# A change to a kernel

A Trainium2 kernel in raw Bass. Each change is traced through the code before it is run; then its result is given, and at the end why.

## The inputs

From the reference program:

~~~python
D_MODEL = 1024
BATCH = 1
SEQ = 256
DEPTH = 4
N_MIXERS = 3
GRID_W = 64
D_FF = 2816
NORM_EPS = 1e-6
HG_HEADS = 8
HG_DK = D_MODEL // HG_HEADS
HG_DV = D_MODEL // HG_HEADS
HG_CHUNK = 16
NA_HEADS = 16
NA_HEAD_DIM = D_MODEL // NA_HEADS
NA_WIN_R = 8
NA_WIN_C = 16
MLA_HEADS = 16
MLA_Q_LORA = 768
MLA_KV_LORA = 256
MLA_NOPE = 64
MLA_ROPE = 32
MLA_V = 64
ROPE_THETA = 10000.0
Q_BLOCK = 128
N_A = (DEPTH + 2) // 3
N_B = (DEPTH + 1) // 3
N_C = DEPTH // 3
NEG_INF = -1e30
DEPTH_2 = 2
HEAD_DIM = 64
CONV_CH = 256
CONV_K = 31
SC_CH = 256
SC_K = 3
SWA_Q_HEADS = 4
SWA_KV_HEADS = 2
WINDOW = 128
BLOCK = 128
FOX_HEADS = 4
N_BUCKETS = 32
MAX_DISTANCE = 128
N_BRANCH = 4
EPS = 1e-6
NEG_INF_2 = -1e30
SWA_COLS = (SWA_Q_HEADS + 2 * SWA_KV_HEADS) * HEAD_DIM
FOX_COLS = 3 * FOX_HEADS * HEAD_DIM + FOX_HEADS
SPLITS = tuple(int(s) for s in np.cumsum(_SIZES)[:-1])
IN_COLS = int(sum(_SIZES))
_drawn_inputs = setup_inputs
def setup_inputs(seed=0):
    out = dict(first_inputs(seed))
    for name, value in second_inputs(seed + 1).items():
        if name != "x":
            out[name + "_2"] = value
    return out
def setup_inputs(seed=0):
    import zlib
    import numpy as np
    out = dict(_drawn_inputs(seed))
    spreads = {}
    factors = {'na_q_norm': 8.0,
     'na_k_norm': 8.0,
     'mla_q_a_norm': 8.0,
     'mla_kv_a_norm': 8.0,
     'mla_q_norm': 8.0,
     'mla_k_norm': 8.0,
     'conf_dw_b_2': 4.549,
     'conf_ln_g_2': 45.752,
     'conf_ln_b_2': 113.125,
     'swa_q_norm_2': 50.442,
     'swa_k_norm_2': 56.626,
     'swa_sink_2': 200.0,
     'fox_q_norm_2': 54.164,
     'fox_k_norm_2': 58.955,
     'ffn2_norm_2': 12.257,
     'rel_bias_2': 49.096,
     'ffn1_norm_2': 8.0,
     'b_forget_2': 28.056,
     'mix_norm_2': 2.68}
    for name, (base, spread) in spreads.items():
        noise = np.random.default_rng([zlib.crc32(name.encode()), seed]).standard_normal(out[name].shape)
        drawn = base * np.exp(spread * noise) if base else spread * noise
        out[name] = __import__('jax').numpy.asarray(drawn.astype(out[name].dtype))
    for name, factor in factors.items():
        out[name] = (out[name] * factor).astype(out[name].dtype)
    return out
~~~

## The kernel

This version passes the check below. Parts that the changes do not touch are left out, as marked.

~~~python
from contextlib import ExitStack
import numpy as np
import concourse.bass as bass
from concourse import mybir
F32 = mybir.dt.float32
F32R = mybir.dt.float32r
BF16 = mybir.dt.bfloat16
U8 = mybir.dt.uint8
ACT = mybir.ActivationFunctionType
ALU = mybir.AluOpType
AX_X = mybir.AxisListType.X
P = 128
T = 256
# ... lines 14 to 67 left out
PARAMS = {}
def _params():
    at = 0
    for name, width in (
        [(f"norm{l}_{s}", KC) for l in range(LAYERS_1 + LAYERS_2) for s in range(3)]
# ... lines 73 to 83 left out
CONSTS = {}
# ... lines 85 to 103 left out
def build(nc, W, PRM, CST, START, RPB, XIN, OUT, TOE_ROWS, TOE):
    ctx = ExitStack()
    with ctx:
        def sb(name, shape, dt=F32):
            return ctx.enter_context(nc.sbuf_tensor(name, shape, dt))
        def sem(name):
            return ctx.enter_context(nc.semaphore(name))
# ... lines 111 to 136 left out
        zero16 = sb("zero16", [1, 4 * P], BF16)
# ... lines 138 to 140 left out
        prod = [ctx.enter_context(nc.psum_tensor(f"prod{i}", [P, 2, T], F32)) for i in range(2)]
        stat = [ctx.enter_context(nc.psum_tensor(f"stat{i}", [P, 2, T], F32)) for i in range(2)]
# ... lines 143 to 202 left out
        pv_done = sem("pv_done")
        ot_high = sem("ot_high")
# ... lines 205 to 209 left out
        def par(name, i=0, n=1, p=P):
            a, _ = PARAMS[name]
# ... lines 212 to 283 left out
        def _(sp):
# ... lines 285 to 328 left out
        def _(pe):
# ... lines 330 to 343 left out
            def bank():
# ... lines 345 to 348 left out
                return prod[n % 2]
            def stat_bank():
# ... lines 351 to 354 left out
                return stat[n % 2]
            def zero(out):
                nc.tensor.matmul(out[:, :, :], zero16[:, 0:P], zero16[:, 0:2 * T], start=True, stop=True, skip_group_check=True)
            def chunks(out, s, rhs, n_chunks=2, k_chunks=KC, first=0, wait=None):
                if wait is not None:
                    zero(out)
                    for k in range(k_chunks):
                        pe.wait_ge(wait, c.up(wait))
                        for n in range(n_chunks):
                            last = three(out[:, n, :], tile_of(s, first + n * k_chunks + k), rhs(k), False, True,
                                         skip_group_check=True)
# ... lines 366 to 422 left out
            def project_tokens(s, n_slabs, cols, k_per_slab):
                out = [bank() for _ in range(TT)]
# ... lines 425 to 429 left out
                        for tt in range(TT):
                            tok = slice(tt * P, (tt + 1) * P)
                            w = (high[:, (s + j) % HIGH, i * cols:(i + 1) * cols], low[:, (s + j) % LOW, i * cols:(i + 1) * cols])
                            last = three(out[tt][:, :, :].rearrange("p a t -> p (a t)")[:, 0:cols],
                                         (xh[:, kk, tok], xl[:, kk, tok]), w, kk == 0, kk == KC - 1)
                    last.then_inc(slab_done, 1)
                    k += len(ks)
            def value_part(out, s, part):
                slab_in(s)
                for i in range(4):
                    k = 4 * part + i
                    for tt, tok in enumerate(slice(t * P, (t + 1) * P) for t in range(TT)):
                        w = (high[:, s % HIGH, i * 2 * T:(i + 1) * 2 * T], low[:, s % LOW, i * 2 * T:(i + 1) * 2 * T])
                        last = three(out[tt][:, :, :].rearrange("p a t -> p (a t)"), (xh[:, k, tok], xl[:, k, tok]), w,
                                     k == 0, k == KC - 1)
                last.then_inc(slab_done, 1)
            def ffn(s0, low_early):
                def gate(out, s):
                    return chunks(out, s, operand)
                def down(s, f, final=False):
                    for n in range(KC):
                        for k in range(2):
                            last = three(acc[n // 2][:, n % 2, :], tile_of(s, 2 * n + k),
                                         (hidh[:, f % 2, k, :], hidl[:, f % 2, k, :]), False, True, skip_group_check=True)
                        if final and n % 2 and n < KC - 1:
                            last.then_inc(pair_done, 1)
                    return last
                base, hids = n_prod[0], c.now(hid_ready)
                assert base % 2 == 0
                opening(s0, low_early)
                if s0 == 0:
                    pe.wait_ge(toe_rows_done, 1)
                for bank_of_sums in acc:
                    zero(bank_of_sums)
                with pe.Fori(0, (FI - 1) // 2) as i:
                    for u in range(2):
                        s = s0 + 2 + 3 * u
                        pe.wait_ge(low_ready, i * TURN + (s + 1))
                        pe.wait_ge(evac, i * 4 + (base + 2 * u + 1))
                        gate(prod[0], s).then_inc(slab_done, 1)
                        pe.wait_ge(low_ready, i * TURN + (s + 2))
                        pe.wait_ge(evac, i * 4 + (base + 2 * u + 2))
                        gate(prod[1], s + 1).then_inc(slab_done, 1)
                        pe.wait_ge(low_ready, i * TURN + (s + 3))
                        pe.wait_ge(hid_ready, i * 2 + (hids + u + 1))
                        down(s + 2, u).then_inc(slab_done, 1)
                n_prod[0] += 2 * (FI - 1)
                slab_in(s0 + FFN_SLABS - 1)
                pe.wait_ge(hid_ready, c.up(hid_ready, FI))
                down(s0 + FFN_SLABS - 1, FI - 1, final=True).then_inc(slab_done, 1)
            def out_projection(s):
                for j in range(4):
                    project(s + j, mixed)
            def attention(kind, heads, scores, values):
                probs, probsT = buffers[kind]
                pairs = heads // 2
                pe.wait_ge(evac, n_prod[0])
                exps = c.now(exp_done)
                c.up(exp_done, heads)
                for i in range(pairs + 3):
                    if i < pairs:
                        if i >= 2:
                            pe.wait_ge(exp_done, exps + 2 * (i - 1))
                        terms = len(scores(2 * i, 0))
                        for tt in range(TT):
                            for n in range(terms):
                                for u in range(2):
                                    lhs, rhs = scores(2 * i + u, tt)[n]
                                    last = nc.tensor.matmul(acc[2 * (i % 2) + u][:, tt, :], lhs, rhs, start=(n == 0),
                                                            stop=(n == terms - 1))
                                    if tt == TT - 1 and n == terms - 1:
                                        last.then_inc(s_done, 1)
                    if i >= 3:
                        pair = i - 3
                        if pair >= 2:
                            pe.wait_ge(ot_ready, ot_base + pair - 1)
                        pe.wait_ge(pt_ready, c.up(pt_ready, 2))
                        for kt in range(TT):
                            for u in range(2):
                                last = nc.tensor.matmul(stat[pair % 2][half64(u), 0, :], values(2 * pair + u, kt), probsT[u][:, kt, :],
# ... lines 510 to 515 stand in the diff
                                for tt in range(TT):
                                    last = nc.tensor.transpose(prod[u][:, kt, tt * P:(tt + 1) * P],
                                                               probs[(2 * (i - 2) + u) % 4][:, tt, kt * P:(kt + 1) * P], ident)
                            last.then_inc(t_done, 1)
            def hg(s):
                opening(s, False)
                for j in range(2, 7):
                    project(s + j)
                b_grown, b_taken, b_copied, b_out = (c.now(x) for x in (tree_ready, tree_taken, copied, mix_taken))
                def sums(name):
                    n = TREE_STEP[name]
                    if n >= 2:
                        kind, g = TREE_STEPS[n - 2]
                        if (kind, g) in COPIES:
                            pe.wait_ge(copied, b_copied + COPIES[kind, g])
                        elif kind == "out":
                            pe.wait_ge(mix_taken, b_out + g + 1)
                        else:
                            pe.wait_ge(tree_taken, b_taken + 7 * g + kind + 1)
                    return acc[2 * (n % 2):2 * (n % 2) + 2]
                def heads_of(g):
                    return [(h, h - g * GROUP) for h in range(g * GROUP, (g + 1) * GROUP)]
                def toks():
                    return [slice(tt * P, (tt + 1) * P) for tt in range(TT)]
                def own_tokens(g):
                    pe.wait_ge(tree_ready, b_grown + GROWN["own", g])
                    out = sums(("own", g))
                    for h, i in heads_of(g):
                        for tok in toks():
                            last = nc.tensor.matmul(out[i // 2][:, i % 2, tok], hg_ks[:, h, tok], hg_q[:, h, tok], start=True, stop=True)
                    last.then_inc(tree_done, 1)
                def level(n, g):
                    half = HALVES[n]
                    if n:
                        pe.wait_ge(keys_ready, c.up(keys_ready))
                    out = sums((n, g))
                    for h, i in heads_of(g):
                        for tok in toks():
                            o = out[i // 2][:, i % 2, tok]
                            if n:
                                last = nc.tensor.matmul(o, hg_km[:, h, tok], sides(hg_qy[:, h, tok], half), start=True, stop=True)
                                continue
                            o4 = o.rearrange("p (b two l) -> p b two l", two=2, l=half)
                            for keys, queries, side in ((hg_kg, hg_qf, 1), (hg_kx, hg_qy, 0)):
                                q4 = queries[:, h, tok].rearrange("p (b two l) -> p b two l", two=2, l=half)
                                last = nc.tensor.matmul(o4[:, :, side, :], keys[:, h, tok], q4[:, :, side, :],
                                                        start=True, stop=True, skip_group_check=True)
                    last.then_inc(tree_done, 1)
                def across(g):
                    lo, hi = toks()
                    pe.wait_ge(tree_ready, b_grown + GROWN[6, g])
                    out = sums(("across", g))
                    for h, i in heads_of(g):
                        nc.tensor.matmul(out[i // 2][:, i % 2, hi], hg_kg[:, h, lo], hg_qf[:, h, hi], start=True, stop=True)
                        last = nc.tensor.matmul(out[i // 2][:, i % 2, lo], hg_kx[:, h, hi], hg_qy[:, h, lo], start=True, stop=True)
                    last.then_inc(tree_done, 1)
                def outputs(g):
                    out = sums(("out", g))
                    for h, i in heads_of(g):
                        for tt, tok in enumerate(toks()):
                            o = out[i // 2][:, i % 2, tok]
                            nc.tensor.matmul(o, hg_v[:, tt, h * P:(h + 1) * P], hg_ad[:, h, tok], start=True, stop=False)
                            last = nc.tensor.matmul(o, hg_v[:, 1 - tt, h * P:(h + 1) * P], hg_ao[:, h, tok], start=False, stop=True)
                    last.then_inc(tree_done, 1)
                def output_sums(g):
                    b = stat_bank()
                    for j in range(2):
                        pe.wait_ge(sq_ready, c.up(sq_ready))
                        for i in range(2):
                            at = 2 * j + i
                            last = nc.tensor.matmul(b[0:32, 0, :], con("whole", 6 - 2 * at, 32), hg_sq[:, GROUP * g + at, :],
                                                    start=(at == 0), stop=(at == 3))
                    last.then_inc(stat_done, 1)
                    return (n_stat[0] - 1) % 2
                def output_spread(q):
                    pe.wait_ge(root_ready, c.up(root_ready))
                    for j in range(2):
                        b = bank()
                        spread(q, [(2 * j + i, b[:, i, :]) for i in range(2)])
                own_tokens(0)
# ... lines 596 to 600 left out
                out = [bank() for _ in range(TT)]
# ... lines 602 to 607 left out
                out = [bank() for _ in range(TT)]
# ... lines 609 to 639 left out
            def spread(q, chunks_out):
                for chunk, out in chunks_out:
                    g, at = chunk // 4, chunk % 4
                    a, _ = CONSTS["spread"]
# ... lines 644 to 650 left out
            def na(s):
# ... lines 652 to 666 left out
                out = [bank() for _ in range(TT)]
# ... lines 668 to 671 left out
                out = [bank() for _ in range(TT)]
# ... lines 673 to 742 left out
            def branches(s):
# ... lines 744 to 778 left out
                def outputs(i):
# ... lines 780 to 782 left out
                    for kt in range(TT):
                        for u in range(2):
                            last = nc.tensor.matmul(stat[i % 2][half64(u), 0, :], br_values(2 * i + u, kt), probsT[u][:, kt, :],
# ... lines 786 to 859 left out
        def _(act):
# ... lines 861 to 933 left out
            def attention(heads, kind):
# ... lines 935 to 937 left out
                for i in range(pairs + 3):
                    for u in range(2):
                        h = 2 * i + u
                        if 2 <= i < pairs + 2:
                            act.wait_ge(t_done, c.up(t_done))
                            nc.scalar.activation(probsT[u], prod[u][:, :, :], ACT.Copy).then_inc(pt_ready, 1)
# ... lines 944 to 950 left out
                    if i >= 3:
                        act.wait_ge(pv_done, c.up(pv_done))
                        nc.scalar.activation(oh[:, i - 3, :], stat[(i - 3) % 2][:, 0, :], ACT.Copy).then_inc(ot_high, 1)
# ... lines 954 to 1084 left out
            def branches(s, gain, l):
# ... lines 1086 to 1124 left out
                def output_high(i):
                    act.wait_ge(pv_done, c.up(pv_done))
                    nc.scalar.activation(oh[:, i, :], stat[i % 2][:, 0, :], ACT.Copy).then_inc(ot_high, 1)
# ... lines 1128 to 1216 left out
        def _(dve):
# ... lines 1218 to 1227 left out
            def product(s=None):
# ... lines 1229 to 1234 left out
                return prod[n % 2]
# ... lines 1236 to 1250 left out
            def variance(width, n, factor=1.0, rows=P):
# ... lines 1252 to 1254 left out
                v.tensor_scalar(var[0:rows, q, 0:width], stat[q][0:rows, :, :].rearrange("p a t -> p (a t)")[:, 0:width],
# ... lines 1256 to 1302 left out
            def columns():
# ... lines 1304 to 1306 left out
                own(v.tensor_copy(rstdT[:, :], stat[q][:, 0, 0:TT]), var_ready)
# ... lines 1308 to 1325 left out
            def ffn(s0, gain, low_early, between=None):
# ... lines 1327 to 1350 left out
                with dve.Fori(0, (FI - 1) // 2) as i:
                    for u in range(2):
# ... lines 1353 to 1356 left out
                        v.tensor_tensor(gs[:, :, :], prod[0][:, :, :], over(rstd[:, :], 2), ALU.mult).then_inc(evac, 1)
# ... lines 1358 to 1364 left out
                        v.tensor_tensor(hid[:, :, :], prod[1][:, :, :], sg[:, :, :], ALU.mult).then_inc(evac, 1)
# ... lines 1366 to 1391 left out
            def attention(heads, kind, scale=None, bias=None):
                probs, _ = buffers[kind]
# ... lines 1394 to 1420 left out
            def low_out(pair):
                dve.wait_ge(ot_high, c.up(ot_high))
                v.tensor_tensor(ol[:, pair, :], stat[pair % 2][:, 0, :], oh[:, pair, :].bitcast(F32), ALU.subtract).then_inc(ot_ready, 1)
# ... lines 1424 to 1428 left out
            def hg(s, which, gain):
# ... lines 1430 to 1503 left out
                def normed_outputs(g):
                    for i in range(2):
# ... lines 1506 to 1508 left out
                        y = prod[n_prod[0] % 2]
# ... lines 1510 to 1580 left out
            def mla(s, gain):
# ... lines 1582 to 1608 left out
                def rotation(src, dst, n):
                    dve.wait_ge(rot_done, c.up(rot_done))
                    b = prod[n_prod[0] % 2]
# ... lines 1612 to 1644 left out
            def branches(s, l, gain):
# ... lines 1646 to 1673 left out
                probs, _ = buffers["branches"]
# ... lines 1675 to 1797 left out
                for i in range(2):
                    last = v.scalar_tensor_tensor(br_conv[:, i, :], stat[q][:, 0, :], -1.0 / (2 * P), br_conv[:, i, :], ALU.mult, ALU.add)
# ... lines 1800 to 1826 left out
            own(v.memset(zero16[:, :], 0.0), zeros_ready)
# ... lines 1828 to 1874 left out
        def _(pool):
# ... lines 1876 to 1993 left out
def layout(z):
# ... lines 1995 to 2003 left out
    for layer, (s1, sm, s2) in enumerate(STAGES):
        l2 = layer - LAYERS_1
        if l2 < 0:
            for i, name in enumerate(("ffn1_norm", "mix_norm", "ffn2_norm")):
                put(f"norm{layer}_{i}", by_chunk(z[name][layer]))
# ... lines 2009 to 2011 left out
        else:
            for i, name in enumerate(("ffn1_norm_2", "mix_norm_2", "ffn2_norm_2")):
                put(f"norm{layer}_{i}", by_chunk(z[name][l2]))
# ... lines 2015 to 2112 left out
~~~

## The check

Each version is built for the chip and then run in the instruction-level simulator with its race detector on. The run must end, and the outputs must be finite and agree with the reference within bounds. A version can fail by a data race, a semaphore race, a deadlock, NaN or inf, wrong values, a read of memory that it has not written, or a refusal by the build. The simulator fills memory that was never written with NaN and refuses most reads of bytes that still belong to an earlier tile.

## Change 1, to the kernel above

~~~diff
--- before.py
+++ after.py
@@ -510,6 +510,8 @@
                                                         start=(kt == 0), stop=(kt == TT - 1))
                         last.then_inc(pv_done, 1)
                     if 2 <= i < pairs + 2:
+                        for _ in range(8):
+                            nc.tensor.matmul(prod[0][:, 0, :], zero16[:, 0:P], zero16[:, 0:T], start=True, stop=True, skip_group_check=True)
                         for u in range(2):
                             pe.wait_ge(p_ready, c.up(p_ready))
                             for kt in range(TT):
~~~

### Trace

1. One hunk, in the PE `attention` loop under `if 2 <= i < pairs + 2:`. It adds eight matmuls before `for u in range(2): pe.wait_ge(p_ready, ...)`. They write PSUM `prod[0][:, 0, :]`, read SBUF `zero16[:, 0:P]` and `zero16[:, 0:T]`, use `start=True, stop=True`, and carry no wait and no increment. Semaphores nearby: `p_ready`, `pt_ready`, `t_done`, `evac`, `pv_done`.

2. Are the operands legal? `zero16` is `[1, 4 * P]` bf16, 512 columns; the slices are 128 and 256 wide, both in bounds. K = 1, M = 128, N = 256. The output is 128 partitions × 256 fp32 = 1 KiB, the first half of the 2 KiB bank of `prod[0]` (`[P, 2, T]` fp32). The Trainium skill, "PSUM — Partial Sum Buffer", limits one matmul output to one bank; 1 KiB fits. No new allocation.

3. Is `zero16` written first? VectorE runs `own(v.memset(zero16[:, :], 0.0), zeros_ready)`. The PE wait on `zeros_ready` lies in lines left out. The PE already reads all 512 columns in `zero(bank_of_sums)` in `ffn`, so the hunk reads no bytes beyond that existing read.

4. Counts: the hunk calls neither `c.up` nor `then_inc`, and `last` is not reassigned by it. Every wait target keeps its value, so no semaphore race or wait cycle is added.

5. Who else touches `prod[0]` inside `attention`? The PE transposes write `prod[u][:, kt, tt * P:(tt + 1) * P]`, then `last.then_inc(t_done, 1)`. ScalarE does `act.wait_ge(t_done, c.up(t_done))` and then `nc.scalar.activation(probsT[u], prod[u][:, :, :], ACT.Copy).then_inc(pt_ready, 1)`. That copy reads the whole bank, including `[:, 0, :]`. Could the zero matmuls of trip i overwrite `prod[0]` while ScalarE still copies the transposes of trip i − 1?

6. The loop by hand for 16 heads: pairs = 8, i = 0..10, hunk active for i = 2..9. Counts are relative to entry.
 - i = 0, 1: scores into `acc` only; hunk skipped.
 - i = 2: the `if i >= 3` block is skipped, and no copy of this call exists yet. Zero matmuls, then transposes; `t_done` reaches 2. ScalarE copies u = 0, 1, taking `pt_ready` to 2.
 - i = 3: `pe.wait_ge(pt_ready, c.up(pt_ready, 2))` waits for 2, taking `c.up(x, 2)` as returning the raised count; its body is left out. PV matmuls follow, then the zero matmuls. Both copies of trip 2 have completed, since the increment sits on the activation itself.
 - i = 6: wait for `pt_ready` ≥ 8, the copies of trips 2 to 5 (4 × 2). The hunk comes after it in the PE program.
 - i = 9: wait for 14, trips 2 to 8 (7 × 2); last zero matmuls, transposes, `t_done` = 16.
 - i = 10: wait for 16; hunk skipped.
 ScalarE cannot have incremented beyond these values, because its next copy needs a `t_done` that the PE gives only after the hunk. The `pt_ready` wait closes the write-after-read for i ≥ 3.

7. Trip i = 2 faces readers from the preceding projections. At entry the PE runs `pe.wait_ge(evac, n_prod[0])`, the count of every product bank handed out so far, and VectorE's printed reads of `prod[0]` in `ffn` end in `.then_inc(evac, 1)`. The other evacuations are left out. The hunk lacks only the `p_ready` wait that the transposes have. Its producer is not printed; by name it guards the SBUF `probs` that the transposes read, which the zero matmuls do not touch. The printed guard for the bank itself is the `evac` wait, and it precedes the hunk. Copies of an earlier `attention` call were already closed by its final `pt_ready` wait.

8. Neighbours on the PE. Before: PV matmuls into `stat[pair % 2]`, whose group ends at `stop=(kt == TT - 1)`; a different tensor. Score groups in `acc` end within the trip. After: transposes into `prod[0][:, 0, :]`. The Trainium skill, "TensorE: Matmul & The Clock Gate", states that matmuls start and end in program order and that a transpose is a matmul, so the zeros land before the transposes.

9. Values. With T = 256 and TT = 2, kt and tt in 0..1 cover all four 128-column blocks of `prod[0]`. The zero matmuls write 0 on columns 0..255 and set their written-bits. A transpose that overwrites gives the probabilities; one that added would add onto exact zeros. Columns 256..511 have their bits cleared by `start=True`, so they are overwritten. Both ways ScalarE copies the same values. No accumulation group is open in that bank at the hunk.

10. Row tiles: the PV outputs use `half64(u)` partitions in `stat`; the zero matmuls start at partition 0, as do the printed transpose operands sliced over all partitions, so one bank sees no second row position.

11. Weighing: the build accepts the shapes, semaphore counts are unchanged, and the zeros are replaced before any read. The riskiest new access is the write to `prod[0][:, 0, :]` against ScalarE's copy of the previous trip, closed by `pe.wait_ge(pt_ready, c.up(pt_ready, 2))`; at i = 2 it is closed by `pe.wait_ge(evac, n_prod[0])`. A residual risk is a `prod[0]` reader in omitted lines. The matmuls act as filler to keep the PE busy, and the version is expected to pass.

Verdict before the run: it passes the check (chance of passing: 85 in 100).

### Result

The version passed the check. It also gave the right result on a Trainium2 chip.

## Why change 1 passed

A near version failed with a data race:

~~~text
PsumBankConflict: PSUM bank conflict (core 0): PE WRITE(stat0) and the earlier Activation READ(stat0) both use PSUM bank 6, partitions 0-31, and nothing orders them: the earlier instruction is Activation instruction #345 and engine PE is only synchronized with Activation instructions through #342.
Prior Instruction I-15568 : ACT Activation wait:S[pv_done]>=1 out=[dt.float32r@ends_set:[[4096, 128], [1, 256]]] in=[dt.float32@stat0_set:[[512, 128], [1, 256]], 0, 1, 0] func=ActivationFunctionType.Copy  update:S[ot_high]++1
[cut]
~~~

From that version to this one:

~~~diff
--- before.py
+++ after.py
@@ -512,5 +512,5 @@
                     if 2 <= i < pairs + 2:
                         for _ in range(8):
-                            nc.tensor.matmul(stat[i % 2][:, 1, :], zero16[:, 0:P], zero16[:, 0:T], start=True, stop=True, skip_group_check=True)
+                            nc.tensor.matmul(prod[0][:, 0, :], zero16[:, 0:P], zero16[:, 0:T], start=True, stop=True, skip_group_check=True)
                         for u in range(2):
                             pe.wait_ge(p_ready, c.up(p_ready))
~~~

The rule, from the Trainium skill's "PSUM — Partial Sum Buffer": two engines on one bank and quadrant must be ordered by a semaphore, even on disjoint columns. The eight filler matmuls carry no wait, so their bank must already be free.

For `prod[0]`, the reader at risk is ScalarE's `activation(probsT[u], prod[u][:, :, :], ACT.Copy).then_inc(pt_ready, 1)` of trip i − 1. From i = 3, `pe.wait_ge(pt_ready, c.up(pt_ready, 2))` precedes the filler and covers it; at i = 2, `pe.wait_ge(evac, n_prod[0])` does. The transposes then replace the zeros.

The near version wrote `stat[i % 2][:, 1, :]`. At i = 4 that is `stat0`, holding pair 0, which ScalarE copies from `[:, 0, :]` after `pv_done` ≥ 1: the message's prior instruction #345. That copy follows the `pt_ready` copies in ScalarE's trip 3, likely ending at #342, so the `pt_ready` wait misses it. The PE instruction is cut from the message, but the filler's target is the only line that differs from the passing version, so the write to `stat0` is a filler matmul; which of the eight is not shown.

The same copy stands in the passing kernel. There the next write to `stat0` in the loop is pair 2 at i = 5, behind `pe.wait_ge(ot_ready, ot_base + pair - 1)`, raised by `low_out` after `ot_high`. At i = 4, pair = 1 and that wait is skipped. The near version on a chip: not run.

The trace in hindsight. The forecast was right. Step 6 decided it: the `pt_ready` wait precedes the filler, and 2, 8, 14, 16 for i = 3, 6, 9, 10 recount correctly for 16 heads. 

Step 3 rested on the unprinted `zeros_ready` wait, step 6 on the unprinted `c.up` and a chosen head count, step 7 on unprinted evacuations and a guess about `p_ready` from its name, step 10 on the unprinted tiling of a K = 1 matmul. The pass under the race detector settles step 11's doubt about a `prod[0]` reader in omitted lines for the simulator; the chip run gave the right result.

To carry over. When filler matmuls without waits are added to a PE loop in raw Bass, find the last access, read or write, by each of ScalarE and VectorE anywhere in the target bank, unused columns included, and check that a wait already passed by the PE counts that access's own increment or one that is ordered after it.
